# A change to a kernel

A Trainium2 kernel in Tile. Each change is traced through the code before it is run; then its result is given, and at the end why.

## The inputs

From the reference program:

~~~python
D_MODEL = 1024
BATCH = 1
SEQ = 512
DEPTH = 2
N_A_LAYERS = DEPTH // 2
N_B_LAYERS = DEPTH - N_A_LAYERS
CONV_WIDTH = 31
HEAD_DIM = 64
N_HEADS = D_MODEL // HEAD_DIM
N_KV_HEADS = N_HEADS // 4
GROUP = N_HEADS // N_KV_HEADS
WINDOW = 128
BLOCK = 128
N_BUCKETS = 32
MAX_DISTANCE = 128
D_FF = -(-8 * D_MODEL // (3 * 256)) * 256
EPS = 1e-6
NEG_INF = -1e30
kernel_name = "yoco_conformer_swa_sink_hybrid"
_drawn_inputs = setup_inputs
def setup_inputs(seed: int = 0) -> dict:
    key = jax.random.key(seed)
    ks = jax.random.split(key, 24)
    f32 = jnp.float32
    D, HD, KVD = D_MODEL, N_HEADS * HEAD_DIM, N_KV_HEADS * HEAD_DIM
    nrm = lambda k, shape, scale: jax.random.normal(k, shape, f32) * scale
    gain = lambda k, shape: 1.0 + 0.05 * jax.random.normal(k, shape, f32)
    return {
        "x": jax.random.normal(ks[0], (BATCH, SEQ, D), f32),
        "norm_mix": gain(ks[1], (DEPTH, D)),
        "norm_ffn": gain(ks[2], (DEPTH, D)),
        "conv_w_pw1": nrm(ks[3], (N_A_LAYERS, D, 2 * D), D ** -0.5),
        "conv_b_pw1": nrm(ks[4], (N_A_LAYERS, 2 * D), 0.02),
        "conv_w_dw": nrm(ks[5], (N_A_LAYERS, CONV_WIDTH, D), CONV_WIDTH ** -0.5),
        "conv_b_dw": nrm(ks[6], (N_A_LAYERS, D), 0.02),
        "conv_ln_g": gain(ks[7], (N_A_LAYERS, D)),
        "conv_ln_b": nrm(ks[8], (N_A_LAYERS, D), 0.02),
        "conv_w_pw2": nrm(ks[9], (N_A_LAYERS, D, D), D ** -0.5),
        "conv_b_pw2": nrm(ks[10], (N_A_LAYERS, D), 0.02),
        "norm_kv": gain(ks[11], (D,)),
        "w_kv": nrm(ks[12], (D, 2 * KVD), D ** -0.5),
        "w_q": nrm(ks[13], (N_B_LAYERS, D, HD), D ** -0.5),
        "w_o": nrm(ks[14], (N_B_LAYERS, HD, D), HD ** -0.5),
        "sinks": nrm(ks[15], (N_B_LAYERS, N_HEADS), 0.5),
        "rel_bias": nrm(ks[16], (N_BUCKETS, N_HEADS), 0.5),
        "ffn_w_up": nrm(ks[17], (DEPTH, D, 2 * D_FF), D ** -0.5),
        "ffn_w_down": nrm(ks[18], (DEPTH, D_FF, D), D_FF ** -0.5),
        "norm_final": gain(ks[19], (D,)),
    }
def setup_inputs(seed=0):
    import zlib
    import numpy as np
    out = dict(_drawn_inputs(seed))
    spreads = {}
    factors = {'conv_b_pw1': 3.659, 'conv_ln_b': 4.162, 'norm_kv': 4.739, 'sinks': 8.0}
    for name, (base, spread) in spreads.items():
        noise = np.random.default_rng([zlib.crc32(name.encode()), seed]).standard_normal(out[name].shape)
        drawn = base * np.exp(spread * noise) if base else spread * noise
        out[name] = __import__('jax').numpy.asarray(drawn.astype(out[name].dtype))
    for name, factor in factors.items():
        out[name] = (out[name] * factor).astype(out[name].dtype)
    return out
~~~

## The kernel

This version passes the check below. Parts that the changes do not touch are left out, as marked.

~~~python
from contextlib import ExitStack, nullcontext
import numpy as np
import concourse.bass as bass
import concourse.tile as tile
from concourse import mybir
from concourse.masks import make_identity
from concourse._compat import with_exitstack
F32 = mybir.dt.float32
F32R = mybir.dt.float32r
AF = mybir.ActivationFunctionType
ALU = mybir.AluOpType
PSUM = bass.MemoryType.PSUM
DRAM = bass.MemoryType.DRAM
P = 128
D = 1024
S = 512
FF = 2816
KT = D // P
FT = FF // P
TAPS = 31
PAD = TAPS - 1
NH = 16
HD = 64
NBLK = S // P
BAND = 2 * P
NBUCKET = 32
EPS = 1e-6
NEG = -1e30
N_WARM = 9
HALVES0 = ((0, 2), (2, 5), (5, 8), (8, 11))
HALVES1 = ((0, 3), (3, 6), (6, 9))
PLAIN = (2, 2)
LAST = (9, 11)
N_DOWN = 3
D_ORDER = (0, 1, 3, 2, 4, 5, 6)
KV_ORDER = (0, 1, 4, 5, 2, 3, 6, 7)
ROUNDS = (3, 4, 3, 4, 3, 4, 4, 5)
N_DIAG = (0, 0, 0, 0, 0, 0, 0, 4)
N_DVE = (9, 8, 9, 8, 9, 8, 8, 4)
ROUND_COLS = [4 * sum(ROUNDS[:ct]) for ct in range(KT + 1)]
Q_HEADS = [g * 8 + s * 4 + j for g in range(2) for j in range(4) for s in range(2)]
HEAD_COLS = np.concatenate([np.arange(h * HD, (h + 1) * HD) for h in Q_HEADS])
PARAM_COLS = {}
# ... lines 44 to 48 left out
NPARAM = _c
def chunk_plan():
    plan = []
    def pw1():
        plan.extend(("pw1", ct, half) for ct in range(KT) for half in range(2))
    def pw2():
        for g in range(2):
            for kp in range(KT // 2):
                plan.append(("pw2", kp, g))
    def ups(layer, lo, hi):
        for pair in range(lo, hi):
            if pair >= PLAIN[layer]:
                plan.extend(("prod", layer, pair, j) for j in range(7))
                continue
            for half in range(2):
                for which in range(2):
                    plan.append(("up", layer, pair, half, which))
    def ffn(layer, lo, hi):
        ups(layer, lo, hi)
        if lo:
            plan.extend(("dprod", layer, (lo, ms), j) for ms in range(2) for j in D_ORDER)
            return
        for g in range(2):
            for kp in range(lo, hi):
                plan.append(("down", layer, kp, g))
    pw1()
    pw2()
    for part in HALVES0:
        ffn(0, *part)
    for half in range(2):
        for part in range(2):
            plan.append(("kv", part, half))
    for quarter in range(4):
        for half in range(2):
            plan.append(("q", half, quarter))
    for part in range(2):
# ... lines 85 to 87 left out
    for part in HALVES1:
# ... lines 89 to 94 left out
PLAN = chunk_plan()
CHUNKS = [c for c in dict.fromkeys(PLAN) if "prod" not in c[0]]
# ... lines 97 to 100 left out
CHUNK_AT = {c: i for i, c in enumerate(CHUNKS)}
# ... lines 102 to 128 left out
def lay_rounds(w):
    taps = w["conv_w_dw"][0].reshape(TAPS, KT, 4, 32)
    t = np.empty((4, 32, ROUND_COLS[-1]), np.float32)
    for ct, r in enumerate(ROUNDS):
        j = TAPS - N_DIAG[ct] - 4 * r
        part = taps[j:j + 4 * r, ct].reshape(r, 4, 4, 32)
        t[:, :, ROUND_COLS[ct]:ROUND_COLS[ct + 1]] = part.transpose(1, 3, 2, 0).reshape(4, 32, 4 * r)
    return t.reshape(P, -1)
def lay_params(w):
    vecs = {
        "mix0": w["norm_mix"][0], "mix1": w["norm_mix"][1],
        "ffn0": w["norm_ffn"][0], "ffn1": w["norm_ffn"][1],
        "b1": w["conv_b_pw1"][0], "bdw": w["conv_b_dw"][0],
        "lng": w["conv_ln_g"][0], "lnb": w["conv_ln_b"][0],
        "b2": w["conv_b_pw2"][0], "kv": w["norm_kv"], "fin": w["norm_final"],
    }
    return np.concatenate([vecs[n].reshape(-1, P) for n in PARAM_COLS]).T.copy()
def band_onehot():
    dist = np.arange(128)
    half = NBUCKET // 2
    ratio = np.log(np.maximum(dist, 1).astype(np.float32) / half) / np.float32(np.log(128 / half))
    large = np.minimum(half + (ratio * (NBUCKET - half)).astype(np.int32), NBUCKET - 1)
    bucket = np.where(dist < half, dist, large)
    t = np.zeros((NBUCKET + 1, 3 * P), np.float32)
    t[NBUCKET, :] = 1.0
    for j in range(128, 256):
        t[NBUCKET, j] = 0.0
        t[bucket[255 - j], j] = 1.0
    return t
@with_exitstack
def hybrid_trunk(ctx: ExitStack, tc: tile.TileContext, xT, W, prm_in, wdw_in, rnd_in, sinks, relb, onehot, fin, out):
    nc = tc.nc
    cpool = ctx.enter_context(tc.tile_pool(name="const", bufs=1))
    quads = ctx.enter_context(tc.tile_pool(name="quads", bufs=11))
    wpool = ctx.enter_context(tc.tile_pool(name="wts", bufs=5))
    tmp = ctx.enter_context(tc.tile_pool(name="tmp", bufs=5))
    small = ctx.enter_context(tc.tile_pool(name="small", bufs=4))
    ps = ctx.enter_context(tc.tile_pool(name="ps", bufs=8, space=PSUM))
    dpool = ctx.enter_context(tc.tile_pool(name="dram", bufs=1, space=DRAM))
    ctr = [0]
    def uid(s):
        ctr[0] += 1
        return f"{s}{ctr[0]}"
    def bank():
        return ps.tile([P, 512], F32, tag="bank", name=uid("bank"))
    def quad(dt=F32R):
        return quads.tile([P, 4, 512], dt, tag="quad", name=uid("quad"))
    def temp():
        return tmp.tile([P, 512], F32, tag="tmp", name=uid("tmp"))
    def f32(ap):
        return ap.bitcast(F32)
# ... lines 180 to 187 left out
    def width(i):
        return N_DOWN * 256 if PLAN[i][0] == "dprod" else 1024
    def load_block(i):
        kind, layer, key, j = PLAN[i]
        if j == 0:
            four[kind, layer, key] = str_pool[0].tile([P, 3, 1024], F32, tag="blocks", name=uid("blocks"))
        if j < 2:
            w = width(i)
            def part(half, which):
                return W[CHUNK_AT[{"prod": "up", "dprod": "dn"}[kind], layer, key, half, which]][:, 0:w]
            f = four[kind, layer, key]
            r = four[kind, layer, key, j] = wpool.tile([P, 1024], F32, tag="raw", name=uid("raw"), bufs=4)
# ... lines 200 to 219 left out
    def load(upto):
        while stream["dma"] < min(len(PLAN), upto):
# ... lines 222 to 239 left out
            r = wpool.tile([P, 1024], F32, tag="raw", name=uid("raw"), bufs=4)
# ... lines 241 to 243 left out
    def advance():
        u = stream["use"]
        load(u + dma_ahead[0])
        while stream["split"] < min(len(PLAN), u + SPLIT_AHEAD, split_limit[0]):
            i = stream["split"]
            if i >= stream["dma"]:
                return
            split_chunk(i)
    def split_chunk(i):
        r = block(i) if "prod" in PLAN[i][0] else raws.pop(i)
        w = width(i)
        stream["split"] = i + 1
        hi = wpool.tile([P, 1024], F32R, tag="whi", name=uid("whi"))[:, 0:w]
        lo = wpool.tile([P, 1024], F32R, tag="wlo", name=uid("wlo"))[:, 0:w]
        with ExitStack() as hold:
            for ins in held[0]:
                hold.enter_context(tc.issue_after(ins))
            done = (nc.scalar.copy(hi, r).ins, lo_engine[0].tensor_sub(lo, r, f32(hi)).ins)
        splits[i] = (hi, lo)
        return done
    class Turn:
        last = None
        def __call__(self, op, *args, **kw):
            with tc.issue_after(self.last) if self.last is not None else nullcontext():
                self.last = op(*args, **kw).ins
    jobs, background, rate, seen = [], [], [0], [0]
    def job(gen, *points):
        jobs.append([gen, points, 0])
    def due_at(points, g):
        for (g0, n0), (g1, n1) in zip(points, points[1:]):
            if g <= g1:
                return n0 + (n1 - n0) * (g - g0) / (g1 - g0)
        return 1 << 30
    def pace():
        g = seen[0] = seen[0] + 1
        for j in list(jobs):
            while j[2] < due_at(j[1], g):
                j[2] += 1
                if next(j[0], "end") == "end":
                    jobs.remove(j)
                    break
    def tick(n):
        while n > 0 and background:
            if next(background[0], "end") == "end":
                background.pop(0)
            else:
                n -= 1
    def flush():
        for j in jobs:
            for _ in j[0]:
                pass
        jobs.clear()
        tick(1 << 30)
# ... lines 297 to 311 left out
    def in_turn(*args, **kw):
        with tc.issue_after(turn[0]) if turn[0] is not None else nullcontext():
            turn[0] = nc.tensor.matmul(*args, **kw).ins
    def mm3_in_turn(out, w, x, start, stop):
        in_turn(out, w[0], x[0], start=start, stop=False)
        in_turn(out, w[0], x[1], start=False, stop=False)
        in_turn(out, w[1], x[0], start=False, stop=stop)
    def mm3(out, w, x, start, stop, **kw):
        nc.tensor.matmul(out, w[0], x[0], start=start, stop=False, **kw)
        nc.tensor.matmul(out, w[0], x[1], start=False, stop=False, **kw)
        nc.tensor.matmul(out, w[1], x[0], start=False, stop=stop, **kw)
    class Act:
        def __init__(self, n):
            self.q = [tuple(quad() for _ in range(2)) for _ in range(-(-n // 4))]
        def __getitem__(self, i):
            a, b = self.q[i // 4]
            return a[:, i % 4, :], b[:, i % 4, :]
    HALF = (slice(0, 256), slice(256, 512))
    hT = cpool.tile([P, KT, S], F32, tag="h", name="h")
    h = [hT[:, i, :] for i in range(KT)]
    prm = cpool.tile([P, NPARAM], F32, tag="prm", name="prm")
    conv_stage = ExitStack()
    cv = conv_stage.enter_context(tc.tile_pool(name="conv", bufs=2))
    wdw = cv.tile([P, KT, TAPS], F32, tag="wdw", name="wdw", bufs=1)
    nc.scalar.dma_start(prm, prm_in)
    warm = small.tile([P, 4], F32, tag="warm", name="warm")
# ... lines 338 to 340 left out
    for i in range(2):
        early.append(tuple(wpool.tile([P, 1024], dt, tag=tag, name=uid(tag), **kw) for dt, tag, kw in
                           ((F32, "raw", dict(bufs=4)), (F32R, "whi", {}), (F32R, "wlo", {}))))
    rnd = cv.tile([P, ROUND_COLS[-1]], F32, tag="rnd", name="rnd", bufs=1)
    nc.scalar.dma_start(early[0][0][:, 0:256], W[0][:, 0:256])
    nc.scalar.dma_start(rnd, rnd_in)
    def load_x(a, b):
        nc.sync.dma_start(hT[:, a:b, :], xT[a:b].rearrange("k p s -> p k s"))
# ... lines 349 to 358 left out
    ones_c = cpool.tile([P, 1], F32, tag="ones_c", name="ones_c")
    nc.gpsimd.memset(ones_c, 1.0)
    ones_m = cpool.tile([P, P], F32, tag="ones_m", name="ones_m")
# ... lines 362 to 365 left out
    ident = cpool.tile([P, P], F32, tag="ident", name="ident")
    make_identity(nc, ident)
    eye = cpool.tile([P, 32], F32, tag="eye", name="eye")
# ... lines 369 to 371 left out
    mhalf = cpool.tile([P, 4], F32, tag="mhalf", name="mhalf")
    nc.gpsimd.memset(mhalf, -0.5)
    def col(name, i):
        c = PARAM_COLS[name] + i
        return prm[:, c:c + 1]
    class Rms:
        def __init__(self, bc, matmul=None):
            self.acc = {}
            self.bc = bc
            self.stage = 0
            self.matmul = matmul or nc.tensor.matmul
        def add(self, t, eng=nc.gpsimd, own=False):
            sq = temp()
            if own:
                eng.tensor_mul(sq, t, t)
            else:
                nc.scalar.square(sq, t)
            if eng in self.acc:
                eng.tensor_add(sq, self.acc[eng], sq)
            self.acc[eng] = sq
        def step1(self):
            if self.stage:
                return
            self.stage = 1
            st = bank()
            parts = [(i, a) for a in self.acc.values() for i in range(NBLK)]
            for n, (i, a) in enumerate(parts):
                self.matmul(st[:, i:i + 1], a[:, i * P:(i + 1) * P], ones_c, start=n == 0, stop=n == len(parts) - 1)
            ms = small.tile([P, 4], F32, tag="ms", name=uid("ms"))
            self.had = nc.vector.tensor_scalar(ms, st[:, 0:4], 1.0 / D, EPS, op0=ALU.mult, op1=ALU.add).ins
            self.rs = small.tile([P, 4], F32, tag="rs", name=uid("rs"))
            nc.gpsimd.tensor_tensor(self.rs, ms, mhalf, op=ALU.pow)
        def step2(self):
            self.step1()
            if self.stage != 2:
                self.stage = 2
                nc.scalar.copy(self.bc, spread(self.rs, self.matmul))
            return self.bc
    def spread(cols, matmul):
        pb = bank()
        for n in range(NBLK):
            matmul(pb[:, n * P:(n + 1) * P], cols[:, n:n + 1].to_broadcast([P, P]), ident, start=n == 0,
                   stop=n == NBLK - 1, skip_group_check=True)
        return pb
    def new_bc():
        return tmp.tile([P, 512], F32, tag="rsbc", name=uid("rsbc"), bufs=1)
    def split_scaled(dst, src, g):
        return (nc.scalar.mul(dst[0], src, g).ins,
                nc.vector.scalar_tensor_tensor(dst[1], src, g, f32(dst[0]), op0=ALU.mult, op1=ALU.subtract).ins)
    def split(dst, src):
        nc.scalar.copy(dst[0], src)
        nc.vector.tensor_sub(dst[1], src, f32(dst[0]))
    def cut(pair, tok):
        return pair[0][:, tok], pair[1][:, tok]
    def down_group(keys, act_of, begun=None):
        banks = begun or [bank() for _ in range(4)]
        last = len(keys) - 1
        for ci, (key, kts) in enumerate(keys):
# ... lines 430 to 435 left out
            for k, m in order:
                sl = slice(m * P, (m + 1) * P)
                w, x = (whi[:, k, sl], wlo[:, k, sl]), act_of(kts + k)
                mm3(banks[m], w, x, ci == 0 and k == 0, ci == last and k == 1, skip_group_check=begun is not None)
        return banks
    def ffn_part(layer, part, xg, rms=None, on_h=None, right=None):
        lo, hi = (HALVES0, HALVES1)[layer][part]
        if lo:
            down_prod(layer, lo, ffn_prod(layer, lo, hi, xg, Rights()), on_h)
# ... lines 445 to 447 left out
        if hi > plain:
            flush()
            hids.append(ffn_prod(layer, plain, hi, right))
        hid = [t for pairs, n in zip(hids, (plain - lo, hi - plain)) for t in (pairs[i] for i in range(2 * n))]
        for g in range(2):
# ... lines 453 to 458 left out
    def halves(t):
        return t.rearrange("p (m s) -> p m s", m=2)
    class Rights:
        SLOT = (0, 1, 2, 4, 5, 3, 6)
        def __init__(self):
            self.hi, self.lo = [], []
        def add(self):
            for t in (self.hi, self.lo):
                if len(t) < N_DOWN - 1:
                    q = quads.tile([P, 8, 256], F32R, tag="quad", name=uid("quad"))
                else:
                    q = hid_pool[0].tile([P, 8, 256], F32R, tag="hid", name=uid("hid"))
                t.append(q)
        def put(self, slot, src):
            n = src.shape[1]
            split(tuple(t[-1][:, slot:slot + n, :] for t in (self.hi, self.lo)), src)
        def finish(self, b1, b2):
            self.add()
            t = halves(temp())
            nc.vector.tensor_sub(t[:, 0], b1[:, 0], b2[:, 0])
            nc.vector.tensor_sub(t[:, 1], b2[:, 1], b2[:, 0])
            self.put(0, b1)
            nc.vector.scalar_tensor_tensor(b2[:, 0], t[:, 0], -1.0, b2[:, 1], op0=ALU.mult, op1=ALU.subtract)
            self.put(2, b2)
            self.put(4, t)
            nc.vector.scalar_tensor_tensor(b1[:, 1], b2[:, 0], -1.0, b1[:, 1], op0=ALU.mult, op1=ALU.subtract)
            self.put(6, b1[:, 1:2])
        def factor(self, j, k):
            return tuple(t[k][:, self.SLOT[j], :] for t in (self.hi, self.lo))
    def down_prod(layer, lo, hid, on_h):
        last = N_DOWN - 1
        for ms in range(2):
            a, b, c = (bank() for _ in range(3))
            def rows(half, tok):
                return hT[:, 4 * half + 2 * ms:4 * half + 2 * ms + 2, tok]
            def add(half, tok, src, op=ALU.add):
                t = rows(half, tok)
                nc.vector.tensor_tensor(t, t, src.rearrange("p (m s) -> p m s", m=2), op=op)
            def product(j, w, dst, ks, first, stop):
                order = [(k, m) for m in range(2) for k in ks] if len(ks) > 1 else [(k, m) for k in ks for m in range(2)]
                for n, (k, m) in enumerate(order):
                    sl = slice(m * P, (m + 1) * P)
                    mm3(dst[:, m * 256:(m + 1) * 256], (w[0][:, k, sl], w[1][:, k, sl]), hid.factor(j, k),
                        first and n == 0, stop and n == len(order) - 1, skip_group_check=True)
            def whole(j, dst, first, stop):
                product(j, get("dprod", layer, (lo, ms), j), dst, range(N_DOWN), first, stop)
# ... lines 505 to 525 left out
    def ffn_up(layer, lo, hi, xg, rms):
        hid = Act(2 * (hi - lo))
        def evac(pair, banks):
            rs_bc = rms.step2()
            for m in range(2):
                t1, t2 = temp(), temp()
                nc.vector.tensor_mul(t1, banks[m], rs_bc)
                nc.scalar.activation(t1, t1, AF.Silu)
                nc.vector.tensor_mul(t2, banks[2 + m], rs_bc)
                nc.gpsimd.tensor_mul(t2, t1, t2)
                split(hid[2 * (pair - lo) + m], t2)
        for pair in range(lo, hi):
            banks = [bank() for _ in range(4)]
            for half in range(2):
                for which in range(2):
# ... lines 541 to 544 left out
                    for k, m in order:
                        sl = slice(m * P, (m + 1) * P)
                        mm3(banks[which * 2 + m], (whi[:, k, sl], wlo[:, k, sl]), xg[half * 4 + k],
                            half == 0 and k == 0, half == 1 and k == 3)
# ... lines 549 to 552 left out
    def right_factors(row, x, tiles):
        b = [[t[:, n] for n in range(2)] for t in tiles]
        t3 = tiles[0][:, 2]
        def parts(j, src, sign=1):
            hi, lo = quad_of(j)
            if sign > 0:
                nc.scalar.copy(hi, src)
                nc.vector.tensor_sub(lo, src, f32(hi))
            else:
                nc.scalar.mul(hi, src, -1.0)
                nc.vector.scalar_tensor_tensor(lo, src, -1.0, f32(hi), op0=ALU.mult, op1=ALU.subtract)
        def quad_of(j):
            q = quads.tile([P, 2, 4, 256], F32R, tag="quad", name=uid("quad"))
            x[j] = q
            return tuple(q[:, n].rearrange("p k s -> p (k s)") for n in range(2))
        def rows(half):
            for k in range(4):
                i = half * 4 + k
                dst = tiles[half][:, 0:2].rearrange("p j (k s) -> p j k s", k=4)[:, :, k, :]
                row(i, dst)
                if k % 2:
                    yield
# ... lines 575 to 596 left out
    def ffn_prod(layer, lo, hi, xs, rights=None):
        hid = Act(2 * (hi - lo)) if rights is None else rights
        for pair in range(lo, hi):
            a, b, c = (bank() for _ in range(3))
            g1, g2 = temp(), temp()
            def hidden(u, g, tok):
                nc.vector.scalar_tensor_tensor(g, u, -1.0, g, op0=ALU.mult, op1=ALU.mult)
                if rights is not None:
                    return
                i = 2 * (pair - lo)
                split(tuple(q[:, i % 4:i % 4 + 2, tok] for q in hid.q[i // 4]), halves(g))
            def product(j, dst, first, last):
                whi, wlo = get("prod", layer, pair, j)
                x = xs[j]
                for n, (k, m) in enumerate((k, m) for m in range(2) for k in range(4)):
                    sl = slice(m * P, (m + 1) * P)
                    mm3(dst[:, m * 256:(m + 1) * 256], (whi[:, k, sl], wlo[:, k, sl]), (x[:, 0, k, :], x[:, 1, k, :]),
                        first and n == 0, last and n == 7, skip_group_check=True)
            def copied(src):
                t = temp()
                nc.scalar.copy(t, src)
                return t
            product(0, a, True, False)
            nc.scalar.copy(g1, a)
            product(1, b, True, True)
            nc.vector.tensor_add(g1, b, g1)
            nc.scalar.activation(g1, g1, AF.Silu)
            product(2, a, False, False)
            nc.scalar.copy(g2, a)
            product(3, c, True, False)
            t3 = copied(c)
# ... lines 628 to 639 left out
        def __init__(self, gains, eng=nc.gpsimd):
            self.gains, self.eng = gains, eng
            self.x, self.rms = None, None
        def on_h(self, i):
            g = self.gains[0]
            if self.x is None:
                self.x = {g: Act(KT)}
                self.rms = Rms(new_bc())
            self.split = split_scaled(self.x[g][i], h[i], col(g, i))
            self.rms.add(h[i], self.eng)
        def later(self):
            for g in self.gains[1:]:
                self.x[g] = Act(KT)
                for i in KV_ORDER:
                    with tc.issue_after(self.split[0]), tc.issue_after(self.split[1]):
                        split_scaled(self.x[g][i], h[i], col(g, i))
                    yield
    def four_by(dt=F32):
        return [q[:, i, :] for q in (quad(dt), quad(dt)) for i in range(4)]
    with conv_stage:
        sk = cpool.tile([P, NH], F32, tag="sk", name="sk")
        fd = dpool.tile([16, NH, 3 * P], F32, tag="fd", name="fd")
        f1 = dpool.tile([1, NH * 3 * P], F32, tag="f1", name="f1")
        def table_in():
            nonlocal oh, lhs
            t = temp()
            oh, lhs = t[0:NBUCKET + 1, 0:3 * P], t[0:NBUCKET + 1, 3 * P:3 * P + NH]
            nc.sync.dma_start(sk, sinks.to_broadcast([P, NH]))
            nc.sync.dma_start(lhs[0:NBUCKET, :], relb)
            nc.sync.dma_start(oh, onehot)
            nc.gpsimd.memset(lhs[NBUCKET:NBUCKET + 1, :], NEG)
        oh = lhs = None
        def table():
            pf = bank()
            fs = temp()[0:NH, 0:3 * P]
            nc.tensor.matmul(pf[0:NH, 0:3 * P], lhs, oh, start=True, stop=True)
            nc.scalar.mul(fs, pf[0:NH, 0:3 * P], -1.0)
            nc.scalar.mul(sk, sk, -1.0)
            nc.sync.dma_start(f1.rearrange("o (h k) -> (o h) k", h=NH), fs)
# ... lines 679 to 688 left out
        tables = [quads.tile([P, 64, 32], F32, tag="quad", name=uid("tables")) for _ in range(2)]
        sel3 = cv.tile([P, 3], F32, tag="sel", name="sel", bufs=1)
# ... lines 691 to 694 left out
        def next_of(kind, tiles):
            used[kind] += 1
            return tiles[used[kind] % len(tiles)]
# ... lines 698 to 702 left out
        def round_weights(cts, after=None):
            for ct in cts:
                at, n = ROUND_COLS[ct], 4 * ROUNDS[ct]
                with tc.issue_after(after) if after is not None else nullcontext():
                    after = nc.vector.tensor_mul(weights_of[ct], eye.unsqueeze(1).to_broadcast([P, n, 32]),
                                                 rnd[:, at:at + n].unsqueeze(2).to_broadcast([P, n, 32])).ins
            return after
        for k in range(KT):
# ... lines 711 to 713 left out
            for i, a, b in {0: ((0, 0, 256),), 1: ((0, 256, 512),), 2: ((0, 512, 1024),),
                            4: ((1, 0, 256),), 5: ((1, 256, 512),), 6: ((1, 512, 1024),)}.get(k, ()):
                r, hi, lo = (t[:, a:b] for t in early[i])
                acts(nc.scalar.copy, hi, r)
                dves(nc.vector.tensor_sub, lo, r, f32(hi))
            if k in (1, 3):
# ... lines 720 to 738 left out
        class Conv:
            def __init__(self, ct):
                self.ct, self.r, self.nd = ct, ROUNDS[ct], N_DVE[ct]
                self.n_diag = N_DIAG[ct]
                self.j0 = TAPS - self.n_diag - 4 * self.r
            def tap(self, j):
                return wdw[:, self.ct, j:j + 1]
            def project(self, inside):
                ct = self.ct
                self.lin, self.gt = bank(), bank()
                for half in range(2):
# ... lines 750 to 753 left out
                    for n, (k, w) in enumerate(order):
                        sl = slice(w * P, (w + 1) * P)
                        mm3_in_turn((self.lin, self.gt)[w], (whi[:, k, sl], wlo[:, k, sl]), x[half * 4 + k],
                                    half + k == 0, half == 1 and k == 3)
                        inside(half, n)
            def gate(self):
                ct = self.ct
                rs_bc = rms0.step2()
                a = self.a = cv.tile([P, PAD + S], F32, tag="apad", name=uid("apad"), bufs=3)
                nc.gpsimd.memset(a[:, 0:PAD], 0.0)
                sig = temp()
                nc.vector.tensor_mul(sig, self.gt, rs_bc)
                gated = nc.scalar.activation(sig, sig, AF.Sigmoid, bias=col("b1", KT + ct)).ins
                nc.vector.tensor_mul(self.lin, self.lin, rs_bc)
                self.gated = nc.vector.scalar_tensor_tensor(a[:, PAD:], self.lin, col("b1", ct), sig, op0=ALU.add,
                                                            op1=ALU.mult).ins
                n = S + 4 * (self.r - 1)
                q = self.q = cv.tile([P, 4, S + 4 * (max(ROUNDS) - 1)], F32, tag="shifted", name=uid("shifted"), bufs=4)
                row = PAD + S
                ad = dpool.tile([P, row], F32, tag=uid("rows"), name=uid("rowsd"))
                copies(nc.sync.dma_start, ad, a)
                for s in range(4):
                    copies(nc.sync.dma_start, q[s * 32:(s + 1) * 32, :, 0:n],
                           bass.AP(tensor=ad.tensor, offset=ad.offset + self.j0 + s,
                                   ap=[[row, 32], [32 * row, 4], [1, n]]))
                for n in range(self.n_diag):
                    with tc.issue_after(gated):
                        nc.scalar.mul(diag[:, n, :], ident, self.tap(TAPS - self.n_diag + n))
            def begin(self):
                self.gate()
                self.products()
                self.taps()
            def diagonals(self):
                self.c = [bank()[:, 0:S // 2] for _ in HALF]
                for half, tok in enumerate(HALF):
                    for n in range(self.n_diag):
                        j = TAPS - self.n_diag + n
                        in_turn(self.c[half], diag[:, n, :], self.a[:, j + tok.start:j + tok.stop], start=n == 0, stop=False,
                                skip_group_check=True)
            def rounds(self, half=None):
                if not self.n_diag:
                    self.c = bank()
                tok, c = (slice(0, S), self.c) if half is None else (HALF[half], self.c[half])
                w = weights_of[self.ct]
                for n in range(self.r):
                    for g in range(4):
                        in_turn(c[g * 32:(g + 1) * 32, :], w[:, g * self.r + n, :],
                                self.q[:, g, 4 * n + tok.start:4 * n + tok.stop], start=n == 0 and not self.n_diag,
                                stop=n == self.r - 1 and not self.n_diag, skip_group_check=True)
            def join(self, half):
                in_turn(self.c[half], ident, y[self.ct][:, HALF[half]], start=False, stop=True, skip_group_check=True)
            def products(self):
                ct, acc = self.ct, None
                for j in range(self.nd, self.j0):
                    pr = next_of(0, slots)
                    src = self.a[:, j:j + S]
                    if acc is None:
                        nc.scalar.activation(pr, src, AF.Identity, scale=self.tap(j), bias=col("bdw", ct))
                        acc = pr
                        continue
                    nc.scalar.mul(pr, src, self.tap(j))
                    to = accs[ct % 4] if j == self.j0 - 1 else pr
                    nc.gpsimd.tensor_add(to, acc, pr)
                    acc = to
                self.acc = acc
            def taps(self):
                ct, nd, c = self.ct, self.nd, bank()
                for i in range(nd):
                    src, to = self.a[:, i:i + S], y[ct] if i == nd - 1 else c
                    if i == 0 and ct < 4:
                        tapped(nc.vector.tensor_scalar, to, src, self.tap(i), None, op0=ALU.mult)
                    else:
                        tapped(nc.vector.scalar_tensor_tensor, to, src, self.tap(i), c if i else shift,
                               op0=ALU.mult, op1=ALU.add)
                nc.gpsimd.tensor_add(y[ct], y[ct], self.acc)
            def last(self):
                ct = self.ct
                self.joined = nc.vector.tensor_add(y[ct], self.c, y[ct]).ins
                if ct == 3:
                    nc.gpsimd.tensor_add(y[ct], y[ct], shift)
        tapped = Turn()
        convs = [Conv(ct) for ct in range(KT)]
        st = [None]
        def shift_rows():
            b = bank()
            for e in range(2):
                in_turn(b, ones_m, y[e], start=e == 0, stop=e == 1)
            nc.scalar.mul(shift, b, -1.0 / 256)
            for t in y[0:2]:
                nc.vector.tensor_add(t, t, shift)
            nc.gpsimd.tensor_add(y[2], y[2], shift)
        def sums(*cts):
            if st[0] is None:
                st[0] = bank()
            src = []
            for i in cts:
                sq = next_of(1, sqs)
                nc.scalar.square(sq, y[i])
                src += [y[i], sq]
            for n, t in enumerate(src):
                in_turn(st[0][n * 32:(n + 1) * 32, :], ones32, t, start=cts[0] == 0, stop=cts[0] == KT - 2 - n // 2 * 2)
        def idle(cols):
            in_turn(bank()[:, 0:cols], ones_m, y[0][:, 0:cols], start=True, stop=True)
        def means(sc, half):
            b = bank()
            for e in range(2):
                n = 2 * half + e
                in_turn(b[:, 2 * e:2 * e + 2], sc[:, n * P:(n + 1) * P], sel, start=e == 0, stop=False)
            return b
        def last_sums(b, c, half):
            tok = HALF[half]
            halves_turn(nc.vector.tensor_copy, y[KT - 1][:, tok], c[half])
            sq = next_of(1, sqs)
            squared = nc.scalar.square(sq[:, tok], c[half]).ins
            for i, t in enumerate((y[KT - 1], sq)):
                for e in range(2):
                    n = 2 * half + e
                    in_turn(b[:, 2 * e + i:2 * e + i + 1], t[:, n * P:(n + 1) * P], inv_d, start=False,
                            stop=i == 1 and e == 1)
            if half == 0:
                with tc.issue_after(squared):
                    nc.scalar.activation(warm, warm, AF.Silu)
        halves_turn = Turn()
        def scales(b):
            dve = Turn()
            mv, m2, var, rr = (small.tile([P, 2], F32, tag=n, name=uid(n)) for n in ("mv", "m2", "var", "rr"))
            dve(nc.vector.tensor_copy, mv, b[:, 0:4:2])
            dve(nc.vector.tensor_mul, m2, mv, mv)
            dve(nc.vector.scalar_tensor_tensor, var, b[:, 1:4:2], EPS, m2, op0=ALU.add, op1=ALU.subtract)
            nc.gpsimd.tensor_tensor(rr, var, mhalf[:, 0:2], op=ALU.pow)
            return mv, rr
        def half_row(cols):
            pb = bank()[:, 0:BAND]
            for e in range(2):
                in_turn(pb[:, e * P:(e + 1) * P], cols[:, e:e + 1].to_broadcast([P, P]), ident, start=e == 0,
                        stop=e == 1, skip_group_check=True)
            return pb
        def inside(ct):
            def at(half, n):
# ... lines 893 to 898 left out
                    split_limit[0] = 2 * KT
                    held[0] = (convs[0].gated,)
                    held[0] = (split_chunk(5)[1],)
                    convs[0].products()
                    convs[0].taps()
                if half == 1 and n == 7 and ct == 2:
                    convs[0].rounds()
                    convs[0].last()
                if (half, n) == (1, 3) and 3 <= ct < KT - 2:
                    convs[ct - 2].rounds()
                    convs[ct - 2].last()
                if half == 1 and n == 7:
                    if ct == 3:
                        table()
                    if ct == 4:
                        shift_rows()
                    if ct in (5, 6):
                        sums(2 * ct - 10, 2 * ct - 9)
            return at
        table_in()
        for ct, c in enumerate(convs):
            c.project(inside(ct))
            if ct:
                c.begin()
        for c in convs[KT - 4:KT - 1]:
            c.rounds()
            c.last()
        split_limit[0] = 1 << 30
        held[0] = (tapped.last, convs[KT - 2].joined)
        advance()
        end = convs[KT - 1]
        end.diagonals()
        sums(KT - 4, KT - 3)
        sums(KT - 2)
        sc = temp()
        shifts = []
        for half in range(2):
            end.rounds(half)
            end.join(half)
            if half == 0:
                nc.scalar.copy(sc, st[0])
            else:
                shifts.append(tuple(half_row(v) for v in of_half))
            b = means(sc, half)
            last_sums(b, end.c, half)
            of_half = scales(b)
        z = Act(KT)
        dve, act, ts = Turn(), Turn(), [temp() for _ in range(KT)]
        def norm(i, half):
            t = ts[i][:, HALF[half]]
            dve(nc.vector.tensor_sub, t, y[i][:, HALF[half]], shifts[half][0])
            dve(nc.vector.tensor_mul, t, t, shifts[half][1])
        def silu(i, tok):
            t, ln = ts[i][:, tok], dict(scale=col("lng", i), bias=col("lnb", i))
            if i == 0:
                act(nc.scalar.activation, z[i][0][:, tok], t, AF.Silu, **ln)
                act(nc.scalar.activation, t, t, AF.Silu, **ln)
            else:
                act(nc.scalar.activation, t, t, AF.Silu, **ln)
                act(nc.scalar.copy, z[i][0][:, tok], t)
        def low(i, tok):
            dve(nc.vector.tensor_sub, z[i][1][:, tok], ts[i][:, tok], f32(z[i][0][:, tok]))
        def first_two(half):
            for i in range(2):
                norm(i, half)
                silu(i, HALF[half])
            for i in range(2):
                low(i, HALF[half])
        def step(k, half):
            tok = HALF[half]
            x = cut(z[k], tok)
            for m in range(4):
                for n, w in enumerate(first_w):
                    in_turn(begun[m][:, tok], w[:, k, m * P:(m + 1) * P], x[0], start=k == half == n == 0, stop=False,
                            skip_group_check=True)
            for m in range(4):
                in_turn(begun[m][:, tok], first_w[0][:, k, m * P:(m + 1) * P], x[1], start=False, stop=False,
                        skip_group_check=True)
        first_two(0)
        first_w = get("pw2", 0, 0)
        begun = [bank() for _ in range(4)]
        pm = half_row(of_half[0])
        step(0, 0)
        shifts.append((pm, half_row(of_half[1])))
        step(1, 0)
        first_two(1)
        step(0, 1)
        step(1, 1)
        for i in range(2, KT):
            for half in range(2):
                norm(i, half)
            silu(i, slice(0, S))
            if i > 2:
                low(i - 1, slice(0, S))
        low(KT - 1, slice(0, S))
    def pw2(z, begun, nxt):
        for g in range(2):
            banks = down_group([(("pw2", kp, g), 2 * kp) for kp in range(KT // 2)], lambda kt: z[kt], None if g else begun)
            for m in range(4):
                i = g * 4 + m
                nc.vector.scalar_tensor_tensor(h[i], banks[m], col("b2", i), h[i], op0=ALU.add, op1=ALU.add)
                nxt.on_h(i)
    attn = ExitStack()
    def open_blocks():
        blocks = ExitStack()
        str_pool[0] = blocks.enter_context(tc.tile_pool(name="blocks", bufs=2))
        hid_pool[0] = blocks.enter_context(tc.tile_pool(name="hid", bufs=2))
        dma_ahead[0] = 9
        return blocks
    def close_blocks(blocks):
        blocks.close()
        str_pool[0] = hid_pool[0] = None
        dma_ahead[0] = 6
    blocks = open_blocks()
    bias_rows = dpool.tile([P, NH, BAND], F32, tag="bias_rows", name="bias_rows")
    def lay_bias():
        yield
        with tc.issue_after(last_load[0]):
            nc.sync.dma_start(fd.rearrange("q h k -> q (h k)"), f1.to_broadcast([16, NH * 3 * P]))
        for p in range(0, P, 16):
            yield
            with tc.issue_after(last_load[0]):
                nc.sync.dma_start(bias_rows[p:p + 16, :, :],
                                  bass.AP(tensor=fd.tensor, offset=fd.offset + 127 - p,
                                          ap=[[NH * 3 * P - 1, 16], [3 * P, NH], [1, BAND]]))
    def read_bias():
        for a in range(0, NH, 4):
            yield
            with tc.issue_after(last_load[0]):
                nc.sync.dma_start(bias[:, a:a + 4, :], bias_rows[:, a:a + 4, :])
    def factors(gain, n, x, idle, tiles):
        for _ in range(idle):
            yield
        rs2 = n.rms.step2().rearrange("p (j s) -> p j s", j=2)
        def row(i, dst):
            nc.vector.scalar_tensor_tensor(dst, h[i].rearrange("p (j s) -> p j s", j=2), col(gain, i), rs2,
                                           op0=ALU.mult, op1=ALU.mult)
        yield from right_factors(row, x, tiles)
        factors_on[0] = False
    def ffn_parts(layer, parts, n, on_h=None):
# ... lines 1039 to 1041 left out
        tiles = [str_pool[0].tile([P, 3, 1024], F32, tag="blocks", name=uid("blocks")),
                 hid_pool[0].tile([P, 2, 1024], F32, tag="hid", name=uid("hid"))]
        block_until.append(-1)
        idle, rate[0] = ((4, 1.5), (6, 2))[layer]
        background.append(factors(gain, n, right, idle, tiles))
        ffn_part(layer, 0, n.x[gain], n.rms, right=right)
        flush()
        rate[0] = 0
        if not layer:
            job(lay_bias(), (seen[0] + 4, 0), (seen[0] + 84, 10))
        for part in range(1, parts):
            ffn_part(layer, part, right, None, on_h if part == parts - 1 else None)
        return right
    n0 = Next(("ffn0",))
    pw2(z, begun, n0)
    nxt = Next(("kv", "mix1"), nc.vector)
    if True:
        ffn_parts(0, 4, n0, nxt.on_h)
        close_blocks(blocks)
        bias = attn.enter_context(tc.tile_pool(name="table", bufs=1)).tile([P, NH, BAND], F32, tag="bias", name="bias")
        job(read_bias(), (seen[0] + 1, 0), (seen[0] + 4, 5))
        at = attn.enter_context(tc.tile_pool(name="attn", bufs=2))
        x, rms = nxt.x, nxt.rms
        background.append(nxt.later())
        rate[0] = 2
        xkv = x["kv"]
        kq = quads.tile([P, 2, 2, 512], F32R, tag="quad", name="kq")
        vq = quads.tile([P, 4, 2, 2, HD], F32, tag="quad", name=uid("vq"))
        kb = [bank() for _ in range(2)]
        vb = [bank() for _ in range(4)]
        for half in range(2):
            whi, wlo = get("kv", 0, half)
            for k in range(4):
                for m in range(2):
                    sl = slice(m * P, (m + 1) * P)
                    mm3(kb[m], (whi[:, k, sl], wlo[:, k, sl]), xkv[KV_ORDER[half * 4 + k]],
                        half == 0 and k == 0, half == 1 and k == 3)
# ... lines 1079 to 1081 left out
            for k in range(4):
                xh, xl = xkv[KV_ORDER[half * 4 + k]]
                for n in range(4):
                    ts = slice(n * P, (n + 1) * P)
                    mm3(vb[n][:, 0:256], (xh[:, ts], xl[:, ts]), (whi[:, k, :], wlo[:, k, :]),
                        half == 0 and k == 0, half == 1 and k == 3)
# ... lines 1088 to 1101 left out
        def query(gp, jp, on_step=None):
            qs[gp, jp] = None
            banks = [bank() for _ in range(2)]
            for half in range(2):
# ... lines 1106 to 1109 left out
                for n, (k, m) in enumerate(order):
                    sl = slice(m * P, (m + 1) * P)
                    mm3_in_turn(banks[m], (whi[:, k, sl], wlo[:, k, sl]), xq[half * 4 + k], half == 0 and k == 0, half == 1 and k == 3)
                    if half == 1 and k == 3:
# ... lines 1114 to 1120 left out
        class Unit:
            def __init__(self, gp, jp, n):
                self.gp, self.jp, self.n = gp, jp, n
                self.qt = slice(n * P, (n + 1) * P)
                self.k0 = max(n - 1, 0) * P
                self.nk = 1 if n == 0 else 2
                self.w = self.nk * P
            def scores(self, first):
                gp, jp, w = self.gp, self.jp, self.w
                rows = [slice(HD * g, HD * (g + 1)) for g in range(2)]
                heads = [gp * 8 + g * 4 + 2 * jp + e for g in range(2) for e in range(2)]
                sc = self.sc = at.tile([P, 4, 1 + BAND], F32, tag="sc", name=uid("sc"), bufs=4)
                sinks4 = sk.rearrange("p (a g j e) -> p a g j e", a=2, g=2, j=2)[:, gp, :, jp, :]
                nc.gpsimd.tensor_copy(sc[:, :, 0].rearrange("p (g e) -> p g e", g=2), sinks4)
                self.m4 = small.tile([P, 4], F32, tag="m4", name=uid("m4"))
                pbs = [bank().rearrange("p (a b) -> p a b", a=2) for _ in range(2)]
# ... lines 1137 to 1143 left out
                for u, hd in enumerate(heads):
                    nc.vector.tensor_tensor_reduce(
                        sc[:, u, 1:1 + w], pbs[u // 2][:, u % 2, 0:w], bias[:, hd, BAND - w:BAND],
                        op0=ALU.add, op1=ALU.min, scale=1.0, scalar=sk[:, hd:hd + 1],
                        accum_out=self.m4[:, u:u + 1])
            def softmax(self):
                sc, w = self.sc, self.w
                sm = small.tile([P, 4], F32, tag="sm", name=uid("sm"))
                for j in range(4):
                    nc.scalar.activation(sc[:, j, 0:1 + w], sc[:, j, 0:1 + w], AF.Exp, bias=self.m4[:, j:j + 1],
                                         scale=-1.0, accum_out=sm[:, j:j + 1])
                nc.vector.reciprocal(sm, sm)
                for j in range(4):
                    nc.gpsimd.tensor_scalar(sc[:, j, 1:1 + w], sc[:, j, 1:1 + w], sm[:, j:j + 1], 0.0,
                                            op0=ALU.mult, op1=ALU.add)
            def transposes(self):
                self.pts = []
                for kb_ in range(self.nk):
                    pt = bank()
                    for j in range(4):
                        in_turn(pt[:, j * P:(j + 1) * P], self.sc[:, j, 1 + kb_ * P:1 + (kb_ + 1) * P], ident,
                                is_transpose=True, start=True, stop=True)
                    pr = at.tile([P, 512], F32, tag="prt", name=uid("prt"), bufs=4)
                    (nc.vector.tensor_copy if kb_ else nc.scalar.copy)(pr, pt)
                    self.pts.append(pr)
            def values(self):
                gp, jp = self.gp, self.jp
# ... lines 1171 to 1179 left out
                src = po.rearrange("p (j q) -> p j q", j=2)
                nc.scalar.copy(hi, src)
                nc.vector.tensor_sub(lo, src, f32(hi))
        def pipeline():
# ... lines 1184 to 1198 left out
        def step():
            next(pipe, None)
        for gp, jp in ((0, 1), (1, 0), (1, 1)):
            query(gp, jp, step)
        nxt = Next(("ffn1",))
        for part in range(2):
            for g in range(2):
                chunks = [get("o", part * 2 + kp, g) for kp in range(2)]
                for ms in ((0, 1), (2, 3)):
                    banks = {m: bank() for m in ms}
                    order = [(kt, m) for kt in range(4) for m in ms]
                    for n, (kt, m) in enumerate(order):
                        sl = slice(m * P, (m + 1) * P)
                        o, k = os_[part, kt // 2], kt % 2
                        mm3_in_turn(banks[m], tuple(w[:, k, sl] for w in chunks[kt // 2]), (o[:, k, :], o[:, 2 + k, :]),
                                    kt == 0, kt == 3)
                        if part == 0 and n == 2:
                            step()
                    for m in ms:
                        i = g * 4 + m
                        nc.vector.tensor_add(h[i], banks[m], h[i])
                        if part == 1:
                            nxt.on_h(i)
    attn.close()
# ... lines 1223 to 1226 left out
    res = ctx.enter_context(tc.tile_pool(name="res", bufs=2))
    gain = res.tile([P, D], F32, tag="gain", name="gain", bufs=1)
    nc.sync.dma_start(gain, fin.to_broadcast([P, D]))
    chunks = {}
    class Block:
        def __init__(self, b):
            self.b, self.tok = b, slice(b * P, (b + 1) * P)
            self.banks = [bank(), bank()]
            self.ss = small.tile([P, 4], F32, tag="ss", name=uid("ss"))
            self.hg = []
            for i in range(KT):
                c = (i % 4) * P
                nc.tensor.matmul(self.banks[i // 4][:, c:c + P], h[i][:, self.tok], ident, is_transpose=True,
                                 start=i % 4 == 0, stop=False)
        def down(self, kp, g):
            if (kp, g) not in chunks:
                chunks[kp, g] = get("down", 1, kp, g)
            whi, wlo = chunks[kp, g]
            for k in range(2):
                a = cut(hid[2 * (kp - LAST[0]) + k], self.tok)
                for n, (x, w) in enumerate(((a[0], whi), (a[0], wlo), (a[1], whi))):
                    nc.tensor.matmul(self.banks[g], x, w[:, k, :], start=False, stop=kp == LAST[1] - 1 and k == 1 and n == 2)
        def half(self, g):
            ss, b = self.ss, self.banks[g]
            sq = res.tile([P, 512], F32, tag="sq", name=uid("sq"))
# ... lines 1252 to 1254 left out
            else:
                nc.vector.scalar_tensor_tensor(ss[:, 3:4], ss[:, 1:2], 1.0 / D, ss[:, 2:3], op0=ALU.mult, op1=ALU.add)
                rs = small.tile([P, 1], F32, tag="rs1", name=uid("rs1"))
                nc.gpsimd.tensor_tensor(rs, ss[:, 3:4], mhalf[:, 0:1], op=ALU.pow)
                self.rs = rs
            t = res.tile([P, 512], F32, tag="hg", name=uid("hg"), bufs=5)
            nc.vector.tensor_mul(t, b, gain[:, g * 512:(g + 1) * 512])
            self.hg.append(t)
        def out(self, w):
            for c in range(0, 512, w):
                for g, t in enumerate(self.hg):
                    t = t[:, c:c + w]
                    if g:
                        nc.vector.tensor_scalar(t, t, self.rs[:, 0:1], None, op0=ALU.mult)
                    else:
                        nc.scalar.mul(t, t, self.rs[:, 0:1])
                    (nc.sync if g else nc.scalar).dma_start(out[self.tok, g * 512 + c:g * 512 + c + w], t)
# ... lines 1272 to 1288 left out
def kernel(**inputs):
# ... lines 1290 to 1305 left out
    args = [nc.dram_tensor(n, a.shape, mybir.dt.from_np(a.dtype), kind="ExternalInput").ap()
            for n, a in arrays.items()]
    args.append(nc.dram_tensor("out_0_dram", (S, D), F32, kind="ExternalOutput").ap())
# ... lines 1309 to 1313 left out
~~~

## The check

Each version is built for the chip and then run in the instruction-level simulator with its race detector on. The run must end, and the outputs must be finite and agree with the reference within bounds. A version can fail by a data race, a semaphore race, a deadlock, NaN or inf, wrong values, a read of memory that it has not written, or a refusal by the build. The simulator fills memory that was never written with NaN and refuses most reads of bytes that still belong to an earlier tile. Tile gives a tile its slot at its first write; tiles of one tag take their slots in the order in which the code first writes them, while other ready work may be reordered; a deadlock over slots is found when the kernel is built.

## Change 1, to the kernel above

~~~diff
--- before.py
+++ after.py
@@ -790,12 +790,12 @@
                         j = TAPS - self.n_diag + n
                         in_turn(self.c[half], diag[:, n, :], self.a[:, j + tok.start:j + tok.stop], start=n == 0, stop=False,
                                 skip_group_check=True)
-            def rounds(self, half=None):
+            def rounds(self, half=None, part=slice(None)):
                 if not self.n_diag:
                     self.c = bank()
                 tok, c = (slice(0, S), self.c) if half is None else (HALF[half], self.c[half])
                 w = weights_of[self.ct]
-                for n in range(self.r):
+                for n in range(self.r)[part]:
                     for g in range(4):
                         in_turn(c[g * 32:(g + 1) * 32, :], w[:, g * self.r + n, :],
                                 self.q[:, g, 4 * n + tok.start:4 * n + tok.stop], start=n == 0 and not self.n_diag,
@@ -932,16 +932,19 @@
         sums(KT - 2)
         sc = temp()
         shifts = []
-        for half in range(2):
-            end.rounds(half)
-            end.join(half)
-            if half == 0:
-                nc.scalar.copy(sc, st[0])
-            else:
-                shifts.append(tuple(half_row(v) for v in of_half))
-            b = means(sc, half)
-            last_sums(b, end.c, half)
-            of_half = scales(b)
+        end.rounds(0)
+        end.join(0)
+        nc.scalar.copy(sc, st[0])
+        end.rounds(1, slice(0, 2))
+        b = means(sc, 0)
+        last_sums(b, end.c, 0)
+        of_half = scales(b)
+        end.rounds(1, slice(2, None))
+        end.join(1)
+        shifts.append(tuple(half_row(v) for v in of_half))
+        b = means(sc, 1)
+        last_sums(b, end.c, 1)
+        of_half = scales(b)
         z = Act(KT)
         dve, act, ts = Turn(), Turn(), [temp() for _ in range(KT)]
         def norm(i, half):
~~~

### Trace

1. The diff, hunk by hunk.
- Hunk 1: `rounds` gains `part=slice(None)` and loops over `range(self.r)[part]`. It touches `self.c` (PSUM, tag `bank`), `self.q` (tag `shifted`), `weights_of[ct]` and the index `n`.
- Hunk 2: the loop over `half` is unrolled, and half 1's rounds are split into `slice(0, 2)`, placed before `means(sc, 0)`, and `slice(2, None)`, placed after the first `scales(b)`. It touches `end.c[0]`, `end.c[1]`, `b`, `st[0]`, `sc`, `y[7]`, the `bank` and `tmp` tags, and the `small` pool. No instruction is added or removed.

2. Callers without `part`. `range(r)[slice(None)]` equals `range(r)`, so `convs[0].rounds()`, `convs[ct - 2].rounds()` and `c.rounds()` emit the same matmuls as before. `end.rounds(0)` does too.

3. Indices for ct = 7. `ROUNDS[7]` = 5, `N_DIAG[7]` = 4, `j0` = 31 − 4 − 20 = 7. `range(5)[0:2]` gives n = 0, 1 and `range(5)[2:]` gives n = 2, 3, 4. Slicing a range keeps the values, so n is not renumbered.
- n = 0, g = 0: weight `w[:, 0, :]`, columns 256:512 of `q[:, 0]`.
- n = 2, g = 1: weight `w[:, 7, :]`, columns 264:520.
- n = 4, g = 3: weight `w[:, 19, :]`, columns 272:528.

`gate` loads `n = S + 4 * (self.r - 1)` = 528 columns, so the last read ends exactly at the loaded edge. Each (n, g) appears once: 8 + 12 = 20 matmuls.

4. Does the second call of `rounds` take a fresh bank or restart the group? `if not self.n_diag: self.c = bank()` is skipped because `n_diag` = 4. `start=n == 0 and not self.n_diag` and the `stop` expression are both False for ct = 7. The group opens in `diagonals` with `start=n == 0` and closes in `join` with `stop=True`. The split leaves those flags where they were.

5. TensorE order after the change, chained by `in_turn`:
- `diagonals`: 4 matmuls to `c[0]`, 4 to `c[1]`.
- `sums(4, 5)` and `sums(6)` to `st[0]`.
- 20 rounds and the join to `c[0]`.
- 8 rounds to `c[1]`.
- `means(sc, 0)`, 2 matmuls to b0, then `last_sums`, 4 matmuls to b0.
- 12 rounds and the join to `c[1]`.
- Two `half_row` banks, then b1.

Does a `start=True` matmul between the two parts clear the written-bits of `c[1]`? The only one is `means`, `start=e == 0`, into `b = bank()`. The Trainium skill, page "PSUM — Partial Sum Buffer", states that a first matmul clears bits only in the bank holding its output. b0 is its own [128, 512] fp32 tile, a whole 2 KiB bank, live together with `c[1]`, so the bits set by the diagonals survive. The same page gives matmuls program order in start and completion, so n = 2 adds onto the result of n = 1.

6. Does the PE write to `c[1]` collide with the reads of `c[0]`? `last_sums(b, end.c, 0)` reads `c[0]` with `tensor_copy` on VectorE and `square` on ScalarE, which may now overlap the 8 early matmuls. `self.c = [bank()[:, 0:S // 2] for _ in HALF]` calls `bank()` once per half, so the halves sit in separate tiles and separate banks. The two readers share `c[0]`'s bank, and Tile serializes two engines on one bank within a tile. No collision arises.

7. Are row tiles involved? Each round uses `w[:, g * self.r + n, :]`, 128 partitions by 32 columns, writing `c[g * 32:(g + 1) * 32, :]`. These are column tiles on disjoint quadrants with a full contraction, and `means` contracts over the 128 partitions of `sc`. No two row tiles meet in a bank.

8. Operands of the moved matmuls. They read `weights_of[7]` and `self.q`. `q` is written by the four DMAs in `gate`, traced in `c.begin()` before this block, and `end.rounds(0)` has already read the same tile earlier in the chain. The calls of `round_weights` are left out; any writer of `weights_of[7]` precedes `end.rounds(0)`, which reads all 20 slices first. Rounds do not read `y`. `last_sums(…, 0)` writes `y[7][:, 0:256]`, and `end.join(1)` reads `y[7][:, 256:512]`, still ahead of `last_sums(…, 1)`, which overwrites those columns with `c[1]`.

9. Python names. In the old loop, trip 1 ran `half_row` on the `of_half` of trip 0, after `join(1)`. The new text has `of_half = scales(b)` for b0, then `end.join(1)`, then `shifts.append(...)`, so `shifts[0]` holds half 0's mean and scale. The final `of_half` is half 1's, which `half_row(of_half[0])` and `half_row(of_half[1])` later put in `shifts[1]`. `nc.scalar.copy(sc, st[0])` precedes both `means` calls. The loop variable `half` is no longer left bound here, and its later uses are parameters or `for half in range(2)`.

10. Can the new order deadlock over slots? First writes in tag `bank` run `c[0]`, `c[1]`, b0, two `half_row` banks, b1, the order of the old loop. `c[1]` takes its slot in `diagonals`, so the early rounds need none. When b0 is first written, the live banks are `c[0]`, `c[1]`, b0 and `st[0]` until its copy: 4 of 8. At b1 they are `c[1]`, two row banks, b1, and at most `c[0]` and b0: 6 of 8. The `sqs` rotation and the tags `mv`, `m2`, `var`, `rr` are called in unchanged sequence.

11. Is there a cycle in the ordering edges? The 8 early matmuls wait on the join of half 0 through `turn`, on the diagonals and on DMAs already traced. `means(sc, 0)` now also follows them and waits on `sc`, whose copy depends only on the `sums`. Nothing the early rounds need comes from `means`, `last_sums` or `scales`. Every edge points backward in trace order.

12. Values. `c[1]` receives diagonals, then n = 0 to 4 per quadrant, then the join, the same summation order as before, so the fp32 sums are unchanged. The open group in `c[1]` spans the group in b0, and all these matmuls carry `skip_group_check=True`. b0's own group, from `start=e == 0` to `stop=i == 1 and e == 1`, stays contiguous on TensorE.

13. Weighing. The change moves 8 matmuls of half 1 ahead of 6 matmuls into b0, with flags, operands and slot order intact, and no fault was found. The riskiest new access is the accumulation into `c[1]` while `c[0]` is read and b0 is opened with `start=True`. It is closed by `self.c = [bank()[:, 0:S // 2] for _ in HALF]` and `b = bank()`, which give each its own bank. The version should pass.

Verdict before the run: it passes the check (chance of passing: 96 in 100).

### Result

The version passed the check.

## Why change 1 passed

A near version was refused by the build:

~~~text
AssertionError: tensor_copy partition size mismatch: AP[0] has 128 partitions, AP[1] has 256 partitions
  line 1313, in kernel: hybrid_trunk(tc, *args)
  line 940, in hybrid_trunk: last_sums(b, end.c[0], 0)
  line 865, in last_sums: halves_turn(nc.vector.tensor_copy, y[KT - 1][:, tok], c[half])
  line 268, in __call__: self.last = op(*args, **kw).ins
~~~

From that version to this one:

~~~diff
--- before.py
+++ after.py
@@ -938,5 +938,5 @@
         end.rounds(1, slice(0, 2))
         b = means(sc, 0)
-        last_sums(b, end.c[0], 0)
+        last_sums(b, end.c, 0)
         of_half = scales(b)
         end.rounds(1, slice(2, None))
@@ -944,5 +944,5 @@
         shifts.append(tuple(half_row(v) for v in of_half))
         b = means(sc, 1)
-        last_sums(b, end.c[1], 1)
+        last_sums(b, end.c, 1)
         of_half = scales(b)
         z = Act(KT)
~~~

The early rounds for half 1 accumulate into `end.c[1]`, whose group stays open while `means` opens another group with `start=e == 0` and half 0 is read out. The Trainium skill, page "PSUM — Partial Sum Buffer", states that a first matmul clears written-bits only in its output's own bank, and that engines collide per bank and quadrant. `self.c = [bank()[:, 0:S // 2] for _ in HALF]` and `b = bank()` give three separate banks. `range(self.r)[part]` keeps n at 0, 1 and then 2, 3, 4.

The unrolled calls must also keep a rule from the code: `last_sums(b, c, half)` does its own indexing with `c[half]`, so it takes the list `end.c`. The lines `last_sums(b, end.c, 0)` and `last_sums(b, end.c, 1)` keep that.

The near version passed `end.c[0]`, already a [128, 256] view. Inside, `c[half]` then indexed that view's first dimension, leaving only the 256 columns, which the message counts as 256 partitions. The build refused `halves_turn(nc.vector.tensor_copy, y[KT - 1][:, tok], c[half])`: "AP[0] has 128 partitions, AP[1] has 256 partitions". That copy line also stands in the passing kernel, where `c` is the list and `c[half]` has 128 partitions. The second call, with `end.c[1]`, has the same fault but was not reached. Behaviour on the chip: not run.

The trace in hindsight. The forecast was right. Steps 5 and 6 decided it through the separate banks; step 6 read `last_sums(b, end.c, 0)` as reaching `c[0]` without testing the argument's form. Step 12 is false in "all these matmuls carry `skip_group_check=True`": the 4 diagonals, 20 rounds and the join into `c[1]` carry it, while the 2 matmuls of `means` and 4 of `last_sums` into b0 do not. Step 7 stands on printed lines: `round_weights` writes `weights_of[ct]` from operands broadcast to `[P, n, 32]`, and `means` takes `sc[:, n * P:(n + 1) * P]` on 128 partitions. Step 8 could not see the calls of `round_weights`, which are left out. The pass settles, for the build and simulator, the interleaved groups and the slot order of step 10.

To carry over. When a loop is unrolled by hand, check each argument against the callee, since a helper that indexes `c[half]` itself needs the list and not an element. When an open PSUM accumulation is split around other matmuls, check that every `start=True` between the parts targets a different bank or different quadrants.
